# A change to a kernel

A Trainium2 kernel in Tile. Each change is traced through the code before it is run; then its result is given, and at the end why.

## The inputs

From the reference program:

~~~python
D_MODEL = 1024
BATCH = 1
SEQ = 512
DEPTH = 2
HG_HEADS = 4
HG_DIM = 64
HG_WIDTH = HG_HEADS * HG_DIM
HG_CHUNK = 64
ATT_HEADS = 4
ATT_DIM = 64
ATT_WIDTH = ATT_HEADS * ATT_DIM
IDX_HEADS = 8
IDX_DIM = 64
TOPK_MAX = 256
Q_BLOCK = 128
ROPE_THETA = 10000.0
SSM_HEADS = 8
SSM_HEADDIM = 64
SSM_WIDTH = SSM_HEADS * SSM_HEADDIM
SSM_GROUPS = 2
SSM_STATE = 128
SSM_CONV = 4
SSM_CHUNK = 128
CONV_CH = SSM_WIDTH + 2 * SSM_GROUPS * SSM_STATE
MIX_WIDTH = HG_WIDTH + ATT_WIDTH + SSM_WIDTH
IN_SPLITS = (HG_WIDTH, HG_WIDTH, HG_WIDTH, HG_WIDTH,
             ATT_WIDTH, ATT_DIM, ATT_DIM, IDX_HEADS * IDX_DIM, IDX_DIM, IDX_HEADS,
             SSM_WIDTH, CONV_CH, SSM_HEADS)
IN_WIDTH = (4 * HG_WIDTH + ATT_WIDTH + 2 * ATT_DIM + IDX_HEADS * IDX_DIM + IDX_DIM + IDX_HEADS
            + SSM_WIDTH + CONV_CH + SSM_HEADS)
D_FF = 2816
EPS = 1e-6
NEG_BIG = -1e30
kernel_name = "hybrid_hgrn2_dsa_ssd_macaron_adaln"
_drawn_inputs = setup_inputs
def setup_inputs(seed: int = 0) -> dict:
    key = jax.random.key(seed)
    ks = jax.random.split(key, 24)
    f32 = jnp.float32
    def nrm(k, shape, s):
        return jax.random.normal(k, shape, f32) * s
    x = nrm(ks[0], (BATCH, SEQ, D_MODEL), 1.0)
    c = nrm(ks[1], (BATCH, D_MODEL), 1.0)
    w_ada = nrm(ks[2], (DEPTH, D_MODEL, 9 * D_MODEL), 0.5 * D_MODEL ** -0.5)
    b_ada = nrm(ks[3], (DEPTH, 9 * D_MODEL), 0.02)
    norm_g = 1.0 + nrm(ks[4], (DEPTH, 3, D_MODEL), 0.05)
    w_ffn_gu = nrm(ks[5], (DEPTH, 2, D_MODEL, 2 * D_FF), D_MODEL ** -0.5)
    w_ffn_down = nrm(ks[6], (DEPTH, 2, D_FF, D_MODEL), D_FF ** -0.5)
    w_in = nrm(ks[7], (DEPTH, D_MODEL, IN_WIDTH), D_MODEL ** -0.5)
    w_out = nrm(ks[8], (DEPTH, MIX_WIDTH, D_MODEL), MIX_WIDTH ** -0.5)
    lb_logits = nrm(ks[9], (DEPTH, HG_WIDTH), 1.0)
    hg_norm_g = 1.0 + nrm(ks[10], (DEPTH, HG_WIDTH), 0.05)
    idx_k_norm_g = 1.0 + nrm(ks[11], (DEPTH, IDX_DIM), 0.05)
    idx_k_norm_b = nrm(ks[12], (DEPTH, IDX_DIM), 0.01)
    conv_w = nrm(ks[13], (DEPTH, SSM_CONV, CONV_CH), SSM_CONV ** -0.5)
    conv_b = nrm(ks[14], (DEPTH, CONV_CH), 0.01)
    dt0 = jnp.exp(jax.random.uniform(ks[15], (DEPTH, SSM_HEADS), f32, math.log(1e-3), math.log(1e-1)))
    dt_bias = dt0 + jnp.log(-jnp.expm1(-dt0))
    a_log = jnp.log(jax.random.uniform(ks[16], (DEPTH, SSM_HEADS), f32, 1.0, 16.0))
    d_skip = 1.0 + nrm(ks[17], (DEPTH, SSM_HEADS), 0.1)
    ssm_norm_g = 1.0 + nrm(ks[18], (DEPTH, SSM_WIDTH), 0.05)
    final_norm_g = 1.0 + nrm(ks[19], (D_MODEL,), 0.05)
    return {"x": x, "c": c, "w_ada": w_ada, "b_ada": b_ada, "norm_g": norm_g,
            "w_ffn_gu": w_ffn_gu, "w_ffn_down": w_ffn_down, "w_in": w_in, "w_out": w_out,
            "lb_logits": lb_logits, "hg_norm_g": hg_norm_g, "idx_k_norm_g": idx_k_norm_g,
            "idx_k_norm_b": idx_k_norm_b, "conv_w": conv_w, "conv_b": conv_b, "dt_bias": dt_bias,
            "a_log": a_log, "d_skip": d_skip, "ssm_norm_g": ssm_norm_g, "final_norm_g": final_norm_g}
def setup_inputs(seed=0):
    import zlib
    import numpy as np
    out = dict(_drawn_inputs(seed))
    spreads = {}
    factors = {'hg_norm_g': 7.421,
     'idx_k_norm_g': 8.0,
     'idx_k_norm_b': 8.0,
     'conv_b': 8.0,
     'd_skip': 3.173,
     'ssm_norm_g': 3.647}
    for name, (base, spread) in spreads.items():
        noise = np.random.default_rng([zlib.crc32(name.encode()), seed]).standard_normal(out[name].shape)
        drawn = base * np.exp(spread * noise) if base else spread * noise
        out[name] = __import__('jax').numpy.asarray(drawn.astype(out[name].dtype))
    for name, factor in factors.items():
        out[name] = (out[name] * factor).astype(out[name].dtype)
    return out
~~~

## The kernel

This version passes the check below. Parts that the changes do not touch are left out, as marked.

~~~python
import math
from contextlib import ExitStack
import numpy as np
import concourse.bacc as bacc
import concourse.bass as bass
import concourse.tile as tile
from concourse import mybir
from concourse.bass_utils import run_bass_kernel_spmd
F32 = mybir.dt.float32
F32R = mybir.dt.float32r
U8 = mybir.dt.uint8
AF = mybir.ActivationFunctionType
OP = mybir.AluOpType
AX = mybir.AxisListType
P = 128
D = 1024
S = 512
NF = D // P
NB = S // P
DEPTH = 2
DFF = 2816
NJ = DFF // P
EPS = 1e-6
NEG = -1e30
GONE = -3e38
TOPK = 128
IH = 8
AH = 4
SH = 8
WAHEAD = 3000
SEQ = "xwxwxwxxxxx"
WE = (1, 0, 0, 1)
KR = (3, 4)
NA = 8
ZD, ZH, ZQ, ZC, ZG = (0.18, 0.44), (0.0, 0.94), (0.15, 0.38), (0.05, 0.76), (0.73, 0.87)
SLOTS = {"H": 16, "A": 12, "B": 16, "C": 16}
WBUF = 3
NU = 18
DSPLIT = ((0, 6), (6, 11))
LEVELS = (64, 32, 16, 8, 4, 2, 1)
C_PERM, C_UP, C_LOW, C_NEG, C_COSF, C_SINF, C_COST, C_SINT, C_END = 0, 128, 256, 384, 512, 1024, 1536, 1664, 1792
V_BADA, V_NG, V_HGG, V_SSG, V_CW, V_CB, V_DS, V_END = 0, 72, 96, 98, 102, 134, 142, 146
R_KG, R_KB, R_DTB, R_ALOG, R_END = 0, 64, 128, 136, 144
def body(nc, tc, A):
    ctx = ExitStack()
    with ctx:
        pool = lambda name, bufs, **kw: ctx.enter_context(tc.tile_pool(name=name, bufs=bufs, **kw))
        cp = pool("consts", 1)
        wp = pool("weights", 4)
        ap = pool("acts", 1)
        sp = pool("small", 2)
        pm = pool("psmm", 3, space=bass.MemoryType.PSUM)
        pq = pool("pssm", 2, space=bass.MemoryType.PSUM)
        V, ACT, PE, GP = nc.vector, nc.scalar, nc.tensor, nc.gpsimd
        def act(tag, name, dt=F32, shape=(P, S)):
            return ap.tile(list(shape), dt, name=name, tag="act" + tag, bufs=SLOTS[tag])
        def mm(name, shape=(P, S)):
            return pm.tile(list(shape), F32, name=name, tag="mm")
        def sm(name, shape=(P, S)):
            return pq.tile(list(shape), F32, name=name, tag="sm", bufs=3)
        def hm(name, shape=(P, S)):
            return pq.tile(list(shape), F32, name=name, tag="hm", bufs=2)
        def blk(b):
            return slice(b * P, (b + 1) * P)
        with tc.high_priority(0):
            ident = cp.tile([P, P], F32, name="ident")
            nc.sync.dma_start(ident, A["ident"])
            cT = cp.tile([P, NF], F32, name="cT")
            nc.sync.dma_start(cT, A["cT"])
            vec = [cp.tile([P, V_END], F32, name=f"vec{l}") for l in range(DEPTH)]
            nc.sync.dma_start(vec[0], A["vecs"][0])
            X = []
            for f in range(NF):
                t = cp.tile([P, S], F32, name=f"x{f}")
                nc.sync.dma_start(t, A["xT"][:, f, :])
                X.append(t)
        cst = cp.tile([P, C_END], F32, name="cst")
        perm = cst[:, C_PERM:C_PERM + P]
        upm = cst[:, C_UP:C_UP + P]
        lowm = cst[:, C_LOW:C_LOW + P]
        negm = cst[:, C_NEG:C_NEG + P]
        cosF = cst[:, C_COSF:C_COSF + S]
        sinF = cst[:, C_SINF:C_SINF + S]
        cosT = cst[:, C_COST:C_COST + P].rearrange("p (b i) -> p b i", b=NB)
        sinT = cst[:, C_SINT:C_SINT + P].rearrange("p (b i) -> p b i", b=NB)
        fng = cp.tile([P, NF], F32, name="fng")
        masks = cp.tile([P, len(LEVELS), NB * 64], U8, name="masks")
        lbl = cp.tile([P, DEPTH, 2], F32, name="lbl")
        rows = [cp.tile([P, R_END], F32, name=f"rows{l}") for l in range(DEPTH)]
        def late_constants():
            nc.sync.dma_start(cst, A["cst"])
            nc.sync.dma_start(vec[1], A["vecs"][1])
            nc.sync.dma_start(fng, A["fng"])
            nc.sync.dma_start(lbl, A["lbl"])
            for l in range(DEPTH):
                nc.sync.dma_start(rows[l], A["rows"][l])
        ones = cp.tile([P, P], F32, name="ones")
        V.memset(ones, 1.0)
        mhalf = cp.tile([P, 16], F32, name="mhalf")
        V.memset(mhalf, -0.5)
        cond = cp.tile([P, NF], F32, name="cond")
        with tc.high_priority(0):
            ACT.activation(cond, cT, AF.Silu)
            crow = cp.tile([P, 2, S], F32, name="crow")
            for h in range(2):
# ... lines 106 to 109 left out
        lbs = cp.tile([P, DEPTH, 2, 2], F32, name="lbs")
        def lower_bounds():
            w = cp.tile([P, 4, 2], F32, name="lbw")
            e0, e1, t0 = w[:, 0], w[:, 1], w[:, 2]
            V.tensor_tensor(t0, lbl[:, 0], lbl[:, 1], op=OP.max)
            V.tensor_tensor(e0, lbl[:, 0], t0, op=OP.subtract)
            V.tensor_tensor(e1, lbl[:, 1], t0, op=OP.subtract)
# ... lines 117 to 126 left out
        mod = [cp.tile([P, NU, 4], F32, name=f"mod{l}") for l in range(DEPTH)]
        gsc = [cp.tile([P, 3, NF], F32, name=f"gsc{l}") for l in range(DEPTH)]
        gate_of = lambda l, i, f: mod[l][:, i * 6 + 4 + f // 4, f % 4:f % 4 + 1]
        shift_of = lambda l, i, f: mod[l][:, i * 6 + f // 2, 2 * (f % 2) + 1:2 * (f % 2) + 2]
        def ada(l, u, first=False):
            part = sp.tile([P, 4, 2], F32, name="adap", bufs=3)
            for q in range(8):
# ... lines 134 to 140 left out
                if first and q % 4 == 3:
                    ada_fin(l, u, part, (c - 1, c + 1))
                    yield
            if not first:
                ada_fin(l, u, part, (0, 4))
        def ada_fin(l, u, part, cs):
# ... lines 147 to 158 left out
        def ada_side(items):
            for it in items:
                if it:
                    for _ in ada(*it):
                        pass
                yield
        HS = S // 2
        half = lambda th: slice(th * HS, (th + 1) * HS)
        ssq_t = {}
        def sumsq(f, eng=GP):
            if f == 0:
                ssq_t["t"] = act("A" if eng is V else "C", "ssq")
                ACT.activation(ssq_t["t"], X[f], AF.Square)
                return
            sq = act("A" if eng is V else "C", "sq")
            ACT.activation(sq, X[f], AF.Square)
            (eng if f < NF - 1 else V).tensor_add(ssq_t["t"], ssq_t["t"], sq)
        def update(f, ps, gate, nxt, done):
            V.scalar_tensor_tensor(X[f], ps, gate, X[f], op0=OP.mult, op1=OP.add)
            if done:
                sumsq(f)
            if nxt:
                xsplit(*nxt, f)
        def rstd(bs, tag):
            n = len(bs)
            ps = tag("msps", (P, n))
            for i, b in enumerate(bs):
                PE.matmul(ps[:, i:i + 1], ssq_t["t"][:, blk(b)], ones[:, 0:1], start=True, stop=True)
            rs = sp.tile([P, n], F32, name="rs")
            V.tensor_scalar(rs, ps, 1.0 / D, EPS, op0=OP.mult, op1=OP.add)
            GP.tensor_tensor(rs, rs, mhalf[:, :n], op=OP.pow)
            return rs
        def spread_rows(rs, tag):
            n = rs.shape[-1]
            rb = tag("rsb", (P, n * P))
            for i in range(n):
                PE.transpose(rb[:, blk(i)], rs[:, i:i + 1].to_broadcast([P, P]), ident)
            return rb
        def first_tiles():
            hh = [act("H", "hhi", F32R) for f in range(NF)]
            hl = [act("H", "hlo", F32R) for f in range(NF)]
            return hh, hl
        ahead = []
        def xsplit(l, i, f):
            hi, lo = act("H", "xhi", F32R), act("H", "xlo", F32R)
            g = gsc[l][:, i, f:f + 1]
            ACT.activation(hi, X[f], AF.Copy, scale=g)
            V.scalar_tensor_tensor(lo, X[f], g, hi.bitcast(F32), op0=OP.mult, op1=OP.subtract)
            ahead.append((hi, lo))
        def lead(l, i, ws, ps):
            ts = []
            with tc.high_priority(WAHEAD):
                for wh, wl, raw in ws:
                    t = act("A", "shw", shape=(P, P))
                    V.tensor_scalar(t, raw[:, blk(0)], shift_of(l, i, 0), None, op0=OP.mult)
                    for q in range(1, NF):
# ... lines 215 to 229 left out
            sb = sp.tile([P, 2], F32, name="sb")
# ... lines 231 to 246 left out
        def weights(src, n, keep=False):
            with tc.high_priority(max(0, min(WAHEAD, tc.cur_priority - floor[0]))):
                raw = wp.tile([P, n], F32, name="wraw", tag="wraw")
                nc.sync.dma_start(raw, src)
                hi = wp.tile([P, n], F32R, name="whi", tag="whi", bufs=WBUF)
                lo = wp.tile([P, n], F32R, name="wlo", tag="wlo", bufs=WBUF)
                ACT.activation(hi, raw, AF.Copy)
                V.tensor_sub(lo, raw, hi.bitcast(F32))
            return (hi, lo, raw) if keep else (hi, lo)
        def mm3(ps, wh, wl, xh, xl, first, last):
            PE.matmul(ps, wh, xh, start=first, stop=False)
            PE.matmul(ps, wh, xl, start=False, stop=False)
            PE.matmul(ps, wl, xh, start=False, stop=last)
        floor = [0, None]
        def begin(pre):
            with tc.high_priority(0):
# ... lines 263 to 268 left out
                W = {}
                def product(k, j):
                    b = blk(k % 4)
                    for (wh, wl), ps in zip(W[j], pre[j]):
                        mm3(ps, wh[k // 4][:, b], wl[k // 4][:, b], hh[k], hl[k], k == 0, k == NF - 1)
                units = [ada(0, u, True) for u in range(4)]
                k = 0
                for step in SEQ:
                    if step == "x":
                        next(units[k // 2], None)
                        t = act("B", "ht")
                        GP.tensor_mul(t, X[k], rb)
# ... lines 281 to 287 left out
                    else:
                        j = len(W)
                        pre[j] = mm("pg"), sm("pu")
                        W[j] = [first_weights(A["wgu"][0, 0, j, g], WE[j], j > 1) for g in range(2)]
# ... lines 292 to 295 left out
        def first_weights(src, eng, big):
            raw = wp.tile([P, 1024], F32, name="wraw", tag="wraw")
            nc.sync.dma_start(raw, src)
            hi, lo = [], []
            if big:
                h = wp.tile([P, 1024], F32R, name="whi", tag="whi", bufs=WBUF)
                t = wp.tile([P, 1024], F32R, name="wlo", tag="wlo", bufs=WBUF)
# ... lines 303 to 310 left out
        def ffn(l, w, side, nxt):
# ... lines 312 to 316 left out
            else:
                pre[0] = mm("pg"), sm("pu")
                hh, hl, sb, rb = lead(l, i, [weights(A["wgu"][l, w, 0, g], 1024, True) for g in range(2)], pre[0])
            for hf in range(2):
                ah, al = [], []
                for jj in range(n):
# ... lines 323 to 325 left out
                    else:
                        pg, pu = mm("pg"), sm("pu")
                        with tc.issue_after(floor[1]):
                            wg, wu = [weights(A["wgu"][l, w, j, g], 1024) for g in range(2)]
                        for (wh, wl), ps in ((wg, pg), (wu, pu)):
                            for k in range(NF):
                                mm3(ps, wh[:, blk(k)], wl[:, blk(k)], hh[k], hl[k], k == 0, k == NF - 1)
                    a = act("C", "a")
                    if j == 0 and (l or i):
                        u = act("C", "u")
                        V.tensor_mul(a, pg, rb)
                        V.tensor_mul(u, pu, rb)
                        ACT.activation(a, a, AF.Silu, bias=sb[:, 0:1])
                        V.scalar_tensor_tensor(a, u, sb[:, 1:2], a, op0=OP.add, op1=OP.mult)
                    else:
                        ACT.activation(a, pg, AF.Silu)
                        V.tensor_mul(a, a, pu)
                    hi, lo = act("A", "ahi", F32R), act("B", "alo", F32R)
# ... lines 344 to 347 left out
                    if l == 0 and i == 0 and j == 0:
                        with tc.issue_after(floor[1]):
                            late_constants()
                    next(side, None)
                for f in range(NF):
                    pd = mm("pd")
                    ws = [weights(A["wdn"][l, w, hf, f, :, j0 * P:j1 * P], (j1 - j0) * P) for j0, j1 in DSPLIT]
                    for (wh, wl), (j0, j1) in zip(ws, DSPLIT):
                        for j in range(j0, j1):
                            mm3(pd, wh[:, blk(j - j0)], wl[:, blk(j - j0)], ah[j], al[j], j == 0, j == n - 1)
                    update(f, pd, gate_of(l, i, f), nxt if hf else None, hf)
                    next(side, None)
        def bc(t, n, m):
            return t[:, :, None].to_broadcast([P, n, m])
        def mixer(l, nxt):
            iqp = [mm("pf") for _ in range(2)]
            hh, hl, sb, rb = lead(l, 1, [weights(A["winF"][l, 2 + c], 1024, True) for c in range(2)], iqp)
            vc, rw = vec[l], rows[l]
            def fm(c):
                wh, wl = weights(A["winF"][l, c], 1024)
                ps = mm("pf")
                for k in range(NF):
                    mm3(ps, wh[:, blk(k)], wl[:, blk(k)], hh[k], hl[k], k == 0, k == NF - 1)
                return ps
            def tm_group(name, n, kc):
                pp = [mm("pt", (P, 2, n)) for _ in range(2)]
                ps = [pp[b // 2][:, b % 2] for b in range(NB)]
                ws = [weights(A[name][l, q], kc * n) for q in range(NF // kc)]
                for kk in range(NF):
                    wh, wl = ws[kk // kc]
                    k = kk % kc
                    wk = slice(k * n, (k + 1) * n)
                    for b in range(NB):
                        o = ps[b]
                        first = kk == 0 and b % 2 == 0
                        last = kk == NF - 1 and b % 2 == 1
                        g = dict(skip_group_check=True)
                        PE.matmul(o, hh[kk][:, blk(b)], wh[:, wk], start=first, stop=False, **g)
                        PE.matmul(o, hl[kk][:, blk(b)], wh[:, wk], start=False, stop=False, **g)
                        PE.matmul(o, hh[kk][:, blk(b)], wl[:, wk], start=False, stop=last, **g)
                return ps
            def rope_fm(ps, c=None):
                raw = act("A", "rraw")
                if c is None:
                    ACT.activation(raw, ps, AF.Copy)
                else:
# ... lines 394 to 403 left out
            iqr = [rope_fm(iqp[c], c) for c in range(2)]
            kx = act("A", "kx", shape=(P, 2, NB, 64))
            av = sp.tile([P, NB, 64], F32, name="av", bufs=1)
            iw = sp.tile([P, NB, IH], F32, name="iw", bufs=1)
            dtr = sp.tile([P, NB, SH], F32, name="dtr", bufs=1)
# ... lines 409 to 416 left out
            mean = sp.tile([P, NB], F32, name="lnm")
# ... lines 418 to 420 left out
            lsq = sp.tile([P, NB, 64], F32, name="lsq", bufs=1)
            ACT.activation(lsq, ik, AF.Square)
            var = sp.tile([P, NB], F32, name="lnv")
# ... lines 424 to 429 left out
            t1 = sp.tile([P, NB, 32], F32, name="rt1")
            kT = []
            for w in (1, 0):
                kr = act("A", "kr", shape=(P, NB, 2, 64))
                x1, x2 = kx[:, w, :, 0:32], kx[:, w, :, 32:64]
                o1, o2 = kr[:, :, 0, 0:32], kr[:, :, 0, 32:64]
# ... lines 436 to 451 left out
            def topk():
                for j in range(1, NB):
                    n = (j + 1) * P
                    acc = act("A", "iacc")
                    for h in range(IH):
                        pl = sm("ipl")
                        ph = slice((h % 2) * 64, (h % 2) * 64 + 64)
                        PE.matmul(pl[:, :n], iqr[h // 2][ph, blk(j)], ikT[ph, :n], start=True, stop=True)
                        rl = act("A", "irl")
                        ACT.activation(rl[:, :n], pl[:, :n], AF.Relu)
                        w = iw[:, j, h:h + 1]
                        if h == 0:
                            V.tensor_scalar(acc[:, :n], rl[:, :n], w, None, op0=OP.mult)
                        else:
                            V.scalar_tensor_tensor(acc[:, :n], rl[:, :n], w, acc[:, :n], op0=OP.mult, op1=OP.add)
                    V.tensor_tensor(acc[:, blk(j)], acc[:, blk(j)], negm, op=OP.add)
                    selb[j] = acc
                yield
                for j in range(1, NB):
                    n = (j + 1) * P
                    acc = selb[j]
                    m8 = sp.tile([P, 8], F32, name="m8")
                    for r in range(TOPK // 8):
                        V.max(m8, acc[:, :n])
                        V.match_replace(acc[:, :n], m8, acc[:, :n], GONE)
                        if r % 4 == 3:
                            yield
                    V.tensor_scalar(acc[:, :n], acc[:, :n], -2e38, NEG, op0=OP.is_gt, op1=OP.mult)
                    V.tensor_tensor(acc[:, blk(j)], acc[:, blk(j)], negm, op=OP.min)
            Yhg = [None, None]
            xbc, sg, sz = [], [], []
            aqr = []
            def queries():
                for c in range(2):
                    aqr.append(rope_fm(fm(c)))
                    yield
            def conv():
                for f in range(NF):
                    ps = fm(10 + f)
                    raw, t = act("C", "xraw"), act("C", "xbc")
                    cw = lambda i: vc[:, V_CW + i * 8 + f:V_CW + i * 8 + f + 1]
                    ACT.activation(raw, ps, AF.Copy)
                    ACT.activation(t, raw, AF.Identity, scale=cw(3), bias=vc[:, V_CB + f:V_CB + f + 1])
                    for s_ in range(1, 4):
                        V.scalar_tensor_tensor(t[:, s_:], raw[:, :S - s_], cw(3 - s_), t[:, s_:],
                                               op0=OP.mult, op1=OP.add)
                    ACT.activation(t, t, AF.Silu)
                    xbc.append(t)
                    yield
            def gates():
                pG = tm_group("winG", 256, 4)
                sg[:] = [act("C", "sg", shape=(P, 2, 256)) for _ in range(2)]
                for b in range(NB):
                    ACT.activation(sg[b // 2][:, b % 2], pG[b], AF.Silu)
                yield
                sz[:] = [act("C", "sz") for _ in range(NB)]
                for half in range(2):
                    pC = tm_group(f"winC{half}", 256, 4)
                    for b in range(NB):
                        ACT.activation(sz[b][:, half * 256:half * 256 + 256], pC[b], AF.Silu)
                    yield
            vv = []
            def hgrn():
                pH = tm_group("winV", 256, 4)
                vv[:] = [act("B", "vv", shape=(P, 2, 256)) for _ in range(2)]
                for b in range(NB):
                    ACT.activation(vv[b // 2][:, b % 2], pH[b], AF.Copy)
                yield
                kf, lf = [], []
                for f in range(2):
                    ps = fm(6 + f)
                    k_, l_ = act("B", "kf"), act("B", "lf")
                    ACT.activation(l_, ps, AF.Sigmoid)
                    ACT.activation(k_, ps, AF.Sigmoid, scale=-1.0)
                    ub = lbs[:, l, 1, f:f + 1]
                    V.tensor_scalar(l_, l_, ub, lbs[:, l, 0, f:f + 1], op0=OP.mult, op1=OP.add)
                    V.tensor_scalar(l_, l_, 1e-30, None, op0=OP.max)
                    ACT.activation(k_, k_, AF.Copy, scale=ub)
                    kf.append(k_)
                    lf.append(l_)
                for f in range(2):
                    ACT.activation(lf[f], lf[f], AF.Ln)
                yield
                q = []
                for f in range(2):
# ... lines 537 to 541 left out
                for f in range(2):
# ... lines 543 to 545 left out
                    bf.append(u)
                Asc = [[act("B", "asc", shape=(P, NB, P)) for _ in range(2)] for _ in range(2)]
                for par in range(2):
                    for f in range(2):
# ... lines 550 to 553 left out
                        V.tensor_tensor(Asc[par][f], ps, ident[:, None, :].to_broadcast([P, NB, P]), op=OP.mult)
                yield
                for li, m in enumerate(LEVELS):
                    g = S // (2 * m)
# ... lines 558 to 569 left out
                    for par in range(2):
                        ph = slice(par * 64, par * 64 + 64)
                        for f in range(2):
# ... lines 573 to 576 left out
                            V.copy_predicated(v4(Asc[par][f].rearrange("p b t -> p (b t)"))[:, :, 1],
                                              masks[:, li].rearrange("p (g m) -> p g m", m=m), v4(ps)[:, :, 1])
                    yield
                kd = [act("B", "kd", shape=(P, NB, P)) for _ in range(2)]
                for f in range(2):
                    e = act("B", "lev")
# ... lines 583 to 591 left out
                    GP.tensor_tensor(q[f], q[f], bf[f], op=OP.mult)
                yield
                St = [None, None]
                hss = sp.tile([P, NB, 4], F32, name="hss")
                for i in range(2):
                    Yhg[i] = act("B", "yhg", shape=(P, 2, 256))
                for b in range(NB):
                    po = hm("hpo", (P, 2, P))
# ... lines 600 to 608 left out
                    if b < NB - 1:
                        for f in range(2):
                            pk = hm("hps", (P, P))
                            PE.matmul(pk, kd[f][:, b], vb[:, blk(f)], start=True, stop=True)
                            sn = sp.tile([P, P], F32, name="hst", bufs=4)
# ... lines 614 to 625 left out
                    sq = sp.tile([P, 4, 64], F32, name="hsq")
                    ACT.activation(sq, o.rearrange("p (h v) -> p h v", h=4), AF.Square)
                    V.tensor_reduce(hss[:, b], sq, axis=AX.X, op=OP.add)
                yield
                hs2 = hss.rearrange("p b h -> p (b h)")
                V.tensor_scalar(hs2, hs2, 1.0 / 64, EPS, op0=OP.mult, op1=OP.add)
                GP.tensor_tensor(hs2, hs2, mhalf, op=OP.pow)
                for b in range(NB):
                    o3 = Yhg[b // 2][:, b % 2].rearrange("p (h v) -> p h v", h=4)
                    V.tensor_tensor(o3, o3, bc(hss[:, b], 4, 64), op=OP.mult)
            def zipped(*gens):
                todo = [[t0, (t1 - t0) / n, g] for g, n, t0, t1 in gens]
                while todo:
                    e = min(todo, key=lambda e: e[0])
                    e[0] += e[1]
                    if next(e[2], e) is e:
                        todo.remove(e)
            Yatt = [act("A", "yatt", shape=(P, 2, 256)) for _ in range(2)]
            def attend(j):
                n = (j + 1) * P
                po = sm("apo", (P, AH, 64))
                rsum = sp.tile([P, AH], F32, name="rsum")
                for h in range(AH):
                    ph = slice((h % 2) * 64, (h % 2) * 64 + 64)
                    pl = sm("apl")
                    PE.matmul(pl[:, :n], aqr[h // 2][ph, blk(j)], akT[ph, :n], start=True, stop=True)
                    pe = act("A", "pexp")
                    mx = sp.tile([P, 1], F32, name="amx", bufs=4)
                    bias = negm if j == 0 else selb[j][:, :n]
                    V.tensor_tensor_reduce(pe[:, :n], pl[:, :n], bias, 1.0, GONE, op0=OP.add, op1=OP.max,
                                           accum_out=mx)
                    V.tensor_scalar(mx, mx, -0.125, None, op0=OP.mult)
                    ACT.activation(pe[:, :n], pe[:, :n], AF.Exp, scale=0.125, bias=mx,
                                   accum_out=rsum[:, h:h + 1])
                    pt = sm("apt")
                    for s_ in range(j + 1):
                        PE.transpose(pt[:, blk(s_)], pe[:, blk(s_)], ident)
                    pT = act("A", "pT")
                    ACT.activation(pT[:, :n], pt[:, :n], AF.Copy)
                    for s_ in range(j + 1):
                        PE.matmul(po[:, h], pT[:, blk(s_)], av[:, s_], start=s_ == 0, stop=s_ == j)
                V.reciprocal(rsum, rsum)
                V.tensor_tensor(Yatt[j // 2][:, j % 2].rearrange("p (h v) -> p h v", h=AH), po,
                                bc(rsum, AH, 64), op=OP.mult)
            def attends():
                for j in range(NB):
                    attend(j)
                    yield
            def dsa():
                yield from topk()
                yield from attends()
            zipped((dsa(), 17, *ZD), (hgrn(), 12, *ZH), (queries(), 2, *ZQ), (conv(), 8, *ZC), (gates(), 3, *ZG))
            Yss = []
            def ssd():
                NH = NB * SH
                fl = lambda t: t.rearrange("p b h -> p (b h)")
                dt = sp.tile([P, NB, SH], F32, name="dt", bufs=1)
                V.tensor_tensor(dtr, dtr, rw[:, None, R_DTB:R_DTB + SH].to_broadcast([P, NB, SH]), op=OP.add)
                u1 = sp.tile([P, NB, SH], F32, name="spu", bufs=1)
                u2 = sp.tile([P, NB, SH], F32, name="spv", bufs=1)
                u3 = sp.tile([P, NB, SH], F32, name="spw", bufs=1)
                V.tensor_scalar(u1, dtr, 0.0, None, op0=OP.max)
                V.scalar_tensor_tensor(fl(u2), fl(u1), -2.0, fl(dtr), op0=OP.mult, op1=OP.add)
                ACT.activation(u2, u2, AF.Exp)
                V.tensor_scalar(u3, u2, 2.0, None, op0=OP.add)
                V.reciprocal(u3, u3)
# ... lines 692 to 697 left out
                V.tensor_mul(dt, dt, u2)
                V.scalar_tensor_tensor(fl(dt), fl(dt), 2.0, fl(u1), op0=OP.mult, op1=OP.add)
                am = sp.tile([P, SH], F32, name="am")
                ACT.activation(am, rw[:, R_ALOG:R_ALOG + SH], AF.Exp)
                da = sp.tile([P, NB, SH], F32, name="da", bufs=1)
                V.tensor_tensor(da, dt, am[:, None, :].to_broadcast([P, NB, SH]), op=OP.mult)
                V.tensor_scalar(da, da, -1.0, None, op0=OP.mult)
                pa = mm("pacs", (P, 3, NH))
                for i, m_ in enumerate((upm, lowm, ones)):
                    PE.matmul(pa[:, i], m_, fl(da), start=True, stop=True)
                acs = sp.tile([P, NB, SH], F32, name="acs", bufs=1)
                dec = sp.tile([P, 3, NB, SH], F32, name="dec", bufs=1)
                V.tensor_copy(fl(acs), pa[:, 0])
                ACT.activation(dec.rearrange("p i b h -> p i (b h)"), pa, AF.Exp)
                dsd = act("H", "dsd", shape=(P, 4, P))
                for f in range(4):
                    GP.tensor_scalar(dsd[:, f], ident, vc[:, V_DS + f:V_DS + f + 1], None, op0=OP.mult)
                prev = None
                sss = sp.tile([P, NB, 2], F32, name="sss")
                for b in range(NB):
                    yield
                    px = mm("pxs")
                    for f in range(4):
                        PE.transpose(px[:, blk(f)], xbc[f][:, blk(b)], ident)
                    xdt = act("H", "xdt", shape=(P, SH, 64))
                    V.tensor_tensor(xdt, px.rearrange("p (h v) -> p h v", h=SH), bc(dt[:, b], SH, 64), op=OP.mult)
                    pcb = mm("pcb", (P, 2, P))
                    for g in range(2):
                        PE.matmul(pcb[:, g], xbc[4 + g][:, blk(b)], xbc[6 + g][:, blk(b)], start=True, stop=True)
                    cbm = sp.tile([P, 2, P], F32, name="cbm")
                    V.tensor_tensor(cbm, pcb, upm[:, None, :].to_broadcast([P, 2, P]), op=OP.mult)
                    mts = []
                    for g in range(2):
                        pr = mm("prow", (P, 4, P))
                        mt = act("H", "mt", shape=(P, 4, P))
                        for r in range(4):
                            h = g * 4 + r
                            PE.transpose(pr[:, r], acs[:, b, h:h + 1].to_broadcast([P, P]), ident)
                        for r in range(4):
                            h = g * 4 + r
                            ACT.activation(mt[:, r], pr[:, r], AF.Relu, scale=-1.0, bias=acs[:, b, h:h + 1])
                        ACT.activation(mt, mt, AF.Exp, scale=-1.0)
                        V.tensor_tensor(mt, mt, cbm[:, g, None, :].to_broadcast([P, 4, P]), op=OP.mult)
                        mts.append(mt)
                    py = mm("pyd")
                    for f in range(4):
                        PE.matmul(py[:, blk(f)], xbc[f][:, blk(b)], dsd[:, f], start=True, stop=False,
                                  skip_group_check=True)
                        for h in (2 * f, 2 * f + 1):
                            PE.matmul(py[:, h * 64:(h + 1) * 64], mts[h // 4][:, h % 4], xdt[:, h], start=False,
                                      stop=True, skip_group_check=True)
                    if b:
                        yb = act("H", "yss")
                        pf = mm("pyo")
                        for g in range(2):
                            PE.matmul(pf[:, g * 256:(g + 1) * 256], xbc[6 + g][:, blk(b)],
                                      prev[:, g * 4:g * 4 + 4], start=True, stop=True)
                        y3 = yb.rearrange("p (h v) -> p h v", h=SH)
                        V.tensor_tensor(y3, pf.rearrange("p (h v) -> p h v", h=SH), bc(dec[:, 0, b], SH, 64), op=OP.mult)
                        V.tensor_add(yb, yb, py)
                        V.tensor_mul(sz[b], sz[b], yb)
                        yb = sz[b]
                    else:
                        yb = sz[b]
                        V.tensor_mul(yb, py, sz[b])
                    Yss.append(yb)
                    for g in range(2):
                        sq = sp.tile([P, 256], F32, name="ssq", bufs=1)
                        ACT.activation(sq, yb[:, g * 256:(g + 1) * 256], AF.Square, accum_out=sss[:, b, g:g + 1])
                    if b < NB - 1:
                        GP.tensor_tensor(xdt, xdt, bc(dec[:, 1, b], SH, 64), op=OP.mult)
                        pbt = mm("pbt", (P, 2, P))
                        for g in range(2):
                            PE.transpose(pbt[:, g], xbc[4 + g][:, blk(b)], ident)
                        bt = sp.tile([P, 2, P], F32, name="bt")
                        ACT.activation(bt, pbt, AF.Copy)
                        pst = mm("pst", (P, SH, 64))
                        for g in range(2):
                            PE.matmul(pst[:, g * 4:g * 4 + 4], bt[:, g], xdt[:, g * 4:g * 4 + 4], start=True, stop=True)
                        nx = act("H", "prev", shape=(P, SH, 64))
                        if b == 0:
                            ACT.activation(nx, pst, AF.Copy)
                        else:
                            GP.tensor_tensor(nx, prev, bc(dec[:, 2, b], SH, 64), op=OP.mult)
                            V.tensor_add(nx, nx, pst)
                        prev = nx
                ss2 = sss.rearrange("p b g -> p (b g)")
                V.tensor_scalar(ss2, ss2, 1.0 / 256, EPS, op0=OP.mult, op1=OP.add)
                GP.tensor_tensor(ss2, ss2, mhalf[:, :2 * NB], op=OP.pow)
                for b in range(NB):
                    for g in range(2):
                        yg = Yss[b][:, g * 256:(g + 1) * 256]
                        V.tensor_scalar(yg, yg, sss[:, b, g:g + 1], None, op0=OP.mult)
            for i in range(2):
                V.tensor_tensor(Yhg[i], Yhg[i], sg[i], op=OP.mult)
            zipped((ssd(), 1, 0, 1))
            def ycols(f, b):
                if f >= 4:
                    return Yss[b][:, blk(f - 4)]
                return (Yhg if f < 2 else Yatt)[b // 2][:, b % 2, blk(f % 2)]
            yh, yl = {}, {}
            def ysplit(f, tag):
                ps = hm("pyt")
                for b in range(NB):
                    PE.transpose(ps[:, blk(b)], ycols(f, b), ident)
                hi, lo = act(tag, "yhi", F32R), act(tag, "ylo", F32R)
                if f in (2, 3):
                    ACT.activation(hi, ps, AF.Copy)
                    V.tensor_sub(lo, ps, hi.bitcast(F32))
                else:
# ... lines 808 to 812 left out
            def project(last):
                order = (4, 5, 6, 7) if last else (0, 1, 2, 3)
                for f in range(NF):
                    if f % 2 == 0:
                        wh, wl = weights(A["wout"][l, last, f // 2], 1024)
                    ps = mm("po") if last else hm("po")
                    for i, k in enumerate(order):
                        w = blk(f % 2 * 4 + i)
                        mm3(ps, wh[:, w], wl[:, w], yh[k], yl[k], i == 0, i == 3)
                    update(f, ps, gate_of(l, 1, f), nxt if last else None, last)
# ... lines 823 to 828 left out
        U = lambda l, *r: [(l, u) for u in r]
# ... lines 830 to 835 left out
        for l in range(DEPTH):
            ffn(l, 0, ada_side(sides.get((l, 0), [])), (l, 1))
            if l == 0:
                with tc.high_priority(WAHEAD):
                    for h in range(2):
                        mraw = wp.tile([P, 4, NB * 64], F32, name="mraw", tag="wraw")
                        n = min(4, len(LEVELS) - 4 * h)
                        nc.sync.dma_start(mraw[:, :n], A["masks"][:, 4 * h:4 * h + n])
                        V.tensor_copy(masks[:, 4 * h:4 * h + n], mraw[:, :n])
                lower_bounds()
            mixer(l, (l, 2))
            ffn(l, 1, ada_side(sides.get((l, 1), [])), None if l == DEPTH - 1 else (l + 1, 0))
        for th in range(2):
            rb = spread_rows(rstd((2 * th, 2 * th + 1), sm), sm)
            for f in range(NF):
                t = act("C", "fin", shape=(P, HS))
                V.scalar_tensor_tensor(t, X[f][:, half(th)], fng[:, f:f + 1], rb, op0=OP.mult, op1=OP.mult)
                nc.sync.dma_start(A["out"][:, f, half(th)], t)
def constants():
    i = np.arange(P)
    inv = (1.0 / (np.float32(10000.0) ** (np.arange(0, 64, 2, dtype=np.float32) / np.float32(64)))).astype(np.float32)
    ang = np.arange(S, dtype=np.float32)[:, None] * inv[None, :]
    cos, sin = np.cos(ang).astype(np.float32), np.sin(ang).astype(np.float32)
    cst = np.zeros((P, C_END), np.float32)
    rot = np.where(i % 64 < 32, i + 32, i - 32)
    cst[rot, C_PERM + i] = 1.0
    cst[:, C_UP:C_UP + P] = i[:, None] <= i[None, :]
    cst[:, C_LOW:C_LOW + P] = i[:, None] > i[None, :]
    cst[:, C_NEG:C_NEG + P] = np.where(i[None, :] > i[:, None], NEG, 0.0)
    cst[:, C_COSF:C_COSF + S] = cos.T[i % 32]
    cst[:, C_SINF:C_SINF + S] = sin.T[i % 32] * np.where(i % 64 < 32, -1.0, 1.0)[:, None]
    cst[:, C_COST:C_COST + P] = cos.reshape(NB, P, 32).transpose(1, 0, 2).reshape(P, P)
    cst[:, C_SINT:C_SINT + P] = sin.reshape(NB, P, 32).transpose(1, 0, 2).reshape(P, P)
    masks = np.zeros((P, len(LEVELS), NB * 64), np.float32)
    for li, m in enumerate(LEVELS):
        t = i.reshape(-1, 2, m)[:, 1].reshape(-1)[None, :]
        s = i[:, None]
        masks[:, li] = np.tile((s // (2 * m) == t // (2 * m)) & (s % (2 * m) < m), (1, NB))
    return cst, masks
def lay_out(x, c, w_ada, b_ada, norm_g, w_ffn_gu, w_ffn_down, w_in, w_out, lb_logits, hg_norm_g,
            idx_k_norm_g, idx_k_norm_b, conv_w, conv_b, dt_bias, a_log, d_skip, ssm_norm_g, final_norm_g):
    C = np.ascontiguousarray
    fm = lambda v: v.reshape(-1, P).T
    I = {}
# ... lines 880 to 890 left out
    for l in range(DEPTH):
        vecs.append(np.concatenate(
            [ba[l], fm(norm_g[l].reshape(-1)), fm(hg_norm_g[l]), fm(ssm_norm_g[l]),
             fm(conv_w[l].reshape(-1)), fm(conv_b[l]), fm(np.repeat(d_skip[l], 64))], axis=1))
        rows.append(np.broadcast_to(np.concatenate([idx_k_norm_g[l], idx_k_norm_b[l], dt_bias[l], a_log[l]]),
                                    (P, R_END)))
    I["vecs"] = C(np.stack(vecs))
    I["rows"] = C(np.stack(rows))
    I["lbl"] = C(lb_logits.reshape(DEPTH, 2, P).transpose(2, 0, 1))
    I["fng"] = C(fm(final_norm_g))
    I["wgu"] = C(w_ffn_gu.reshape(DEPTH, 2, NF, P, 2, NJ, P).transpose(0, 1, 5, 4, 3, 2, 6)
                 .reshape(DEPTH, 2, NJ, 2, P, 1024))
    I["wdn"] = C(w_ffn_down.reshape(DEPTH, 2, 2, NJ // 2, P, NF, P).transpose(0, 1, 2, 5, 4, 3, 6)
                 .reshape(DEPTH, 2, 2, NF, P, NJ // 2 * P))
    hq, hf, hi, hg, aq, ak, av, iq, ik, iw, sz, sxbc, sdt = np.split(
        w_in, [256, 512, 768, 1024, 1280, 1344, 1408, 1920, 1984, 1992, 2504, 3528], axis=2)
    F = np.concatenate([aq, iq, hf, hq, sxbc], axis=2)
    I["winF"] = C(F.reshape(DEPTH, NF, P, 18, P).transpose(0, 3, 2, 1, 4).reshape(DEPTH, 18, P, 1024))
    def tm(parts, kc):
        w = np.concatenate(parts, axis=2)
        n = w.shape[2]
        return C(w.reshape(DEPTH, NF // kc, kc, P, n).transpose(0, 1, 3, 2, 4).reshape(DEPTH, NF // kc, P, kc * n))
    I["winV"] = tm([hi], 4)
    I["winB"] = tm([ak, av, ik, iw, sdt], 4)
    I["winG"] = tm([hg], 4)
    I["winC0"] = tm([sz[:, :, :256]], 4)
    I["winC1"] = tm([sz[:, :, 256:]], 4)
    I["wout"] = C(w_out.reshape(DEPTH, 2, 4, P, 4, 2, P).transpose(0, 1, 4, 3, 5, 2, 6).reshape(DEPTH, 2, 4, P, 1024))
    I["cst"], I["masks"] = constants()
    I["ident"] = np.eye(P, dtype=np.float32)
    return I
def build(I):
    nc = bacc.Bacc("TRN2", target_bir_lowering=False, num_devices=1)
    A = {k: nc.dram_tensor(k, v.shape, mybir.dt.from_np(v.dtype), kind="ExternalInput").ap() for k, v in I.items()}
    A["out"] = nc.dram_tensor("out", (P, NF, S), F32, kind="ExternalOutput").ap()
    with tile.TileContext(nc, schedule_with_timeline_sim=True) as tc:
        body(nc, tc, A)
    if not nc.is_finalized():
        nc.finalize()
    return nc
def kernel(**inputs):
    I = lay_out(**{k: np.asarray(v) for k, v in inputs.items()})
    nc = build(I)
    r = run_bass_kernel_spmd(nc, [I], core_ids=[0])
    out = r.results[0]["out"]
    return np.ascontiguousarray(out.transpose(1, 0, 2).reshape(D, S).T)[None]
~~~

## The check

Each version is built for the chip and then run in the instruction-level simulator with its race detector on. The run must end, and the outputs must be finite and agree with the reference within bounds. A version can fail by a data race, a semaphore race, a deadlock, NaN or inf, wrong values, a read of memory that it has not written, or a refusal by the build. The simulator fills memory that was never written with NaN and refuses most reads of bytes that still belong to an earlier tile. Tile gives a tile its slot at its first write; tiles of one tag take their slots in the order in which the code first writes them, while other ready work may be reordered; a deadlock over slots is found when the kernel is built. The race detector takes semaphore waits and drains, with what follows from them, as order. Queue order serves between TensorE's matmuls and transposes, except in the row-tile case below; on another engine it does not order a compute instruction's write after an earlier compute instruction's read, whatever the distance. It also counts as data races, when nothing orders them, two engines on one PSUM bank and 32-partition quadrant, reads included; two matmuls from different row tiles of one tiling mode into one bank and quadrant; and two Pool instructions in which different Q7 cores both read or both write the same 16 partitions, the cores being counted from each operand's start partition. A wait on an engine's compute instruction covers its earlier compute instructions. Most reads of SBUF or PSUM bytes last written under another tensor's name are refused, padding included.

## Change 1, to the kernel above

~~~diff
--- before.py
+++ after.py
@@ -33,12 +33,14 @@
 KR = (3, 4)
 NA = 8
 ZD, ZH, ZQ, ZC, ZG = (0.18, 0.44), (0.0, 0.94), (0.15, 0.38), (0.05, 0.76), (0.73, 0.87)
-SLOTS = {"H": 16, "A": 12, "B": 16, "C": 16}
+ZS = (0.75, 1.0)
+WRAW = 3
+SLOTS = {"H": 16, "A": 11, "B": 16, "C": 13, "D": 6}
 WBUF = 3
 NU = 18
 DSPLIT = ((0, 6), (6, 11))
 LEVELS = (64, 32, 16, 8, 4, 2, 1)
-C_PERM, C_UP, C_LOW, C_NEG, C_COSF, C_SINF, C_COST, C_SINT, C_END = 0, 128, 256, 384, 512, 1024, 1536, 1664, 1792
+C_UP, C_LOW, C_NEG, C_COSF, C_SINF, C_COST, C_SINT, C_END = 0, 128, 256, 384, 896, 1408, 1536, 1664
 V_BADA, V_NG, V_HGG, V_SSG, V_CW, V_CB, V_DS, V_END = 0, 72, 96, 98, 102, 134, 142, 146
 R_KG, R_KB, R_DTB, R_ALOG, R_END = 0, 64, 128, 136, 144
 def body(nc, tc, A):
@@ -46,7 +48,7 @@
     with ctx:
         pool = lambda name, bufs, **kw: ctx.enter_context(tc.tile_pool(name=name, bufs=bufs, **kw))
         cp = pool("consts", 1)
-        wp = pool("weights", 4)
+        wp = pool("weights", WRAW)
         ap = pool("acts", 1)
         sp = pool("small", 2)
         pm = pool("psmm", 3, space=bass.MemoryType.PSUM)
@@ -75,7 +77,6 @@
                 nc.sync.dma_start(t, A["xT"][:, f, :])
                 X.append(t)
         cst = cp.tile([P, C_END], F32, name="cst")
-        perm = cst[:, C_PERM:C_PERM + P]
         upm = cst[:, C_UP:C_UP + P]
         lowm = cst[:, C_LOW:C_LOW + P]
         negm = cst[:, C_NEG:C_NEG + P]
@@ -504,11 +505,13 @@
                 for b in range(NB):
                     ACT.activation(sg[b // 2][:, b % 2], pG[b], AF.Silu)
                 yield
-                sz[:] = [act("C", "sz") for _ in range(NB)]
+                zs = [act("C", "sz") for _ in range(NB)]
                 for half in range(2):
                     pC = tm_group(f"winC{half}", 256, 4)
                     for b in range(NB):
-                        ACT.activation(sz[b][:, half * 256:half * 256 + 256], pC[b], AF.Silu)
+                        ACT.activation(zs[b][:, half * 256:half * 256 + 256], pC[b], AF.Silu)
+                    if half:
+                        sz.extend(zs)
                     yield
             vv = []
             def hgrn():
@@ -638,8 +641,11 @@
                 while todo:
                     e = min(todo, key=lambda e: e[0])
                     e[0] += e[1]
-                    if next(e[2], e) is e:
+                    r = next(e[2], e)
+                    if r is e:
                         todo.remove(e)
+                    elif r == "wait":
+                        e[0] = max(e[0], min(t[0] for t in todo if t is not e) + 1e-6)
             Yatt = [act("A", "yatt", shape=(P, 2, 256)) for _ in range(2)]
             def attend(j):
                 n = (j + 1) * P
@@ -674,7 +680,6 @@
             def dsa():
                 yield from topk()
                 yield from attends()
-            zipped((dsa(), 17, *ZD), (hgrn(), 12, *ZH), (queries(), 2, *ZQ), (conv(), 8, *ZC), (gates(), 3, *ZG))
             Yss = []
             def ssd():
                 NH = NB * SH
@@ -709,17 +714,19 @@
                 dec = sp.tile([P, 3, NB, SH], F32, name="dec", bufs=1)
                 V.tensor_copy(fl(acs), pa[:, 0])
                 ACT.activation(dec.rearrange("p i b h -> p i (b h)"), pa, AF.Exp)
-                dsd = act("H", "dsd", shape=(P, 4, P))
+                dsd = act("D", "dsd", shape=(P, 4, P))
                 for f in range(4):
                     GP.tensor_scalar(dsd[:, f], ident, vc[:, V_DS + f:V_DS + f + 1], None, op0=OP.mult)
                 prev = None
                 sss = sp.tile([P, NB, 2], F32, name="sss")
+                while len(xbc) < NF:
+                    yield "wait"
                 for b in range(NB):
                     yield
                     px = mm("pxs")
                     for f in range(4):
                         PE.transpose(px[:, blk(f)], xbc[f][:, blk(b)], ident)
-                    xdt = act("H", "xdt", shape=(P, SH, 64))
+                    xdt = act("D", "xdt", shape=(P, SH, 64))
                     V.tensor_tensor(xdt, px.rearrange("p (h v) -> p h v", h=SH), bc(dt[:, b], SH, 64), op=OP.mult)
                     pcb = mm("pcb", (P, 2, P))
                     for g in range(2):
@@ -729,7 +736,7 @@
                     mts = []
                     for g in range(2):
                         pr = mm("prow", (P, 4, P))
-                        mt = act("H", "mt", shape=(P, 4, P))
+                        mt = act("D", "mt", shape=(P, 4, P))
                         for r in range(4):
                             h = g * 4 + r
                             PE.transpose(pr[:, r], acs[:, b, h:h + 1].to_broadcast([P, P]), ident)
@@ -746,8 +753,10 @@
                         for h in (2 * f, 2 * f + 1):
                             PE.matmul(py[:, h * 64:(h + 1) * 64], mts[h // 4][:, h % 4], xdt[:, h], start=False,
                                       stop=True, skip_group_check=True)
+                    while len(sz) < NB:
+                        yield "wait"
                     if b:
-                        yb = act("H", "yss")
+                        yb = act("D", "yss")
                         pf = mm("pyo")
                         for g in range(2):
                             PE.matmul(pf[:, g * 256:(g + 1) * 256], xbc[6 + g][:, blk(b)],
@@ -774,7 +783,7 @@
                         pst = mm("pst", (P, SH, 64))
                         for g in range(2):
                             PE.matmul(pst[:, g * 4:g * 4 + 4], bt[:, g], xdt[:, g * 4:g * 4 + 4], start=True, stop=True)
-                        nx = act("H", "prev", shape=(P, SH, 64))
+                        nx = act("D", "prev", shape=(P, SH, 64))
                         if b == 0:
                             ACT.activation(nx, pst, AF.Copy)
                         else:
@@ -788,9 +797,10 @@
                     for g in range(2):
                         yg = Yss[b][:, g * 256:(g + 1) * 256]
                         V.tensor_scalar(yg, yg, sss[:, b, g:g + 1], None, op0=OP.mult)
+            zipped((dsa(), 17, *ZD), (hgrn(), 12, *ZH), (queries(), 2, *ZQ), (conv(), 8, *ZC), (gates(), 3, *ZG),
+                   (ssd(), 5, *ZS))
             for i in range(2):
                 V.tensor_tensor(Yhg[i], Yhg[i], sg[i], op=OP.mult)
-            zipped((ssd(), 1, 0, 1))
             def ycols(f, b):
                 if f >= 4:
                     return Yss[b][:, blk(f - 4)]
@@ -857,8 +867,6 @@
     ang = np.arange(S, dtype=np.float32)[:, None] * inv[None, :]
     cos, sin = np.cos(ang).astype(np.float32), np.sin(ang).astype(np.float32)
     cst = np.zeros((P, C_END), np.float32)
-    rot = np.where(i % 64 < 32, i + 32, i - 32)
-    cst[rot, C_PERM + i] = 1.0
     cst[:, C_UP:C_UP + P] = i[:, None] <= i[None, :]
     cst[:, C_LOW:C_LOW + P] = i[:, None] > i[None, :]
     cst[:, C_NEG:C_NEG + P] = np.where(i[None, :] > i[:, None], NEG, 0.0)
~~~

### Trace

1. Hunks in order.
- Constants: `ZS` and `WRAW = 3` are new. `SLOTS` goes from H16/A12/B16/C16 to H16/A11/B16/C13/D6. `C_PERM` goes and `C_END` falls from 1792 to 1664.
- `wp` defaults to 3 buffers instead of 4 (tag `wraw`).
- The `perm` view is removed.
- `gates`: the `sz` tiles are built in `zs` and published by `sz.extend(zs)` after half 1.
- `zipped` handles a yielded `"wait"`.
- The first `zipped` call moves below `ssd`, which joins it as `(ssd(), 5, *ZS)`.
- `dsd`, `xdt`, `mt`, `yss` and `prev` move from tag actH to actD. Two wait loops appear in `ssd`.
- The separate `zipped((ssd(), 1, 0, 1))` goes. The host drops the permutation columns.

2. Space. Activation slots go from 60 to 62, each 512 fp32 = 2048 bytes per partition: +4096. `wraw` loses one 1024-element fp32 buffer: -4096. `cst` loses 128 floats: -512. The net is -512 bytes, so SBUF does not grow. PSUM tags are unchanged.

3. Constant offsets. UP 0..128, LOW 128..256, NEG 256..384, COSF 384..896, SINF 896..1408, COST 1408..1536, SINT 1536..1664. Each width matches its view (128 or 512), and host and kernel share the names. `i` is still defined for the remaining host lines. Does anything still name `perm`? No printed line does. Part of `rope_fm` is left out, so its use there cannot be excluded from the print.

4. Order of the generators. `conv` steps by 0.71/8 = 0.08875 from 0.05, so its eighth call, which appends `xbc[7]`, falls at 0.671. `gates` steps by 0.0467 from 0.73: `sg` at 0.73, half 0 at 0.777, half 1 at 0.823. `ssd` steps by 0.05 from 0.75. At 0.75 it computes `dt`, `acs`, `dec` and `dsd`, finds `len(xbc)` = 8 and yields in block 0. At 0.80 it runs block 0 up to `py`, finds `len(sz)` = 0 and yields `"wait"`. Its key is already 0.85, so `max` changes nothing much. At 0.823 `sz` gets four tiles. At 0.85 `ssd` continues and multiplies `py` by `sz[0]`. Could `min` see an empty list? At the only wait `gates` is still in `todo`, so no. `sz` is extended once per `mixer` call, and `Yss` is defined before the moved call. The later `ycols` reads `Yss` after `zipped` has run `ssd` out.

5. Tag actC, 13 slots. Long-lived tiles: eight `xbc`, two `sg`, four `sz`, fourteen in all. Is that a deadlock? The `xraw` tiles free after their taps. With 8 + 2 + 3 = 13 taken, the fourth `sz` tile waits at its first write, `ACT.activation(zs[b][:, ...], pC[b], AF.Silu)` with b = 3, half 0. What can free a slot? `xbc` lasts until block 3 of `ssd`, which follows. But `sg` is last read by `V.tensor_tensor(Yhg[i], Yhg[i], sg[i], op=OP.mult)`. That multiply needs `hgrn` and `sg` only, not `ssd`, although it is written after the `zipped` call. Other ready work may be reordered, so it can run while `sz[3]` waits.

6. Does `hgrn` itself depend on what is stuck? Its calls come at 0.0783 apart: the seven levels end by 0.705, before `gates`. Left for 0.783, 0.862 and 0.94 are `kd`, the state loop and the normalisation. The printed PSUM there is `hm` (`hpo`, `hps`), a tag of its own with two buffers. Tiles come from B and the `small` pool. Some lines are left out, but no printed line there takes an `mm` or actC tile. So `Yhg` can be finished, `sg` released, and `sz[3]` written.

7. PSUM tag mm, three buffers, during that delay. First-write order: the two half-0 banks, `pxs`, `pcb`, two `prow`, `pyd`, then the two half-1 banks. The second half-0 bank is held until `sz[3]` has a slot. `pxs`, `pcb` and `prow` are freed one by one by VectorE or ScalarE readers, and `pyd` then holds a second buffer. The first half-1 bank takes the third. The second half-1 bank waits for the half-0 bank, thus for `sg`, which step 6 frees independently. Without the delay `pyd` plus two half-1 banks is exactly three, and those banks do not need `pyd`. From block 1 `pyd` and `pyo` need two together, with both gate groups evacuated. No cycle results.

8. Tag actD, six slots. Block 1 first writes, with `dsd` and the old `prev` live: `xdt`, `mt`, `mt`, `yss`, making six. The next `prev` is a seventh, but both `mt` tiles end with the `py` matmuls, written earlier, so a slot opens. `yss` ends at `V.tensor_mul(sz[b], sz[b], yb)`. Block 2's `xdt` comes after, when block 1's `xdt`, `mt` and `yss` tiles have ended. The pattern repeats, and block 3 writes no `prev`.

9. Tag actA, 11 slots. The FFN keeps `ahi` for 11 j's: exactly 11, with `alo` in B. Half 1's first `ahi` waits for half 0's down products, which do not depend on it. In `topk`, counting four query tiles, two key tiles and one `aqr` gives 7 at most in the printed picture. For j = 3 come `acc`1, `acc`2, `irl` and `acc`3: 11, and the first `irl` ends when `acc` is written. Tight, but it closes. `ada` and `first_weights` have unseen lines, so any tile they take from A or C cannot be counted.

10. `wraw` with three. `lead` keeps two raw tiles, read by its `shw` products, and one stays for others. `tm_group` and `DSPLIT` use two sets, and the raw tile ends after the split into `whi` and `wlo`. No printed group needs four raw tiles at once.

11. Values and hazards. `zs` is fully written by halves 0 and 1 in columns 0..256 and 256..512, before `ssd` reads it. `py` crosses a yield, but its bank stays its own until released. The group inside it opens and completes before that yield. Per the Trainium skill on PSUM, a `first_mm` clears written-bits over a whole bank, on the 32-partition quadrants that the matmul writes. The new interleaving puts other tiles in other banks, so `py` is not disturbed. Operands keep engine and memory, and Pool still touches only SBUF.

12. Forecast. The riskiest new access is the first write of `sz[3]` with 13 actC slots. The multiply of `Yhg` by `sg` closes it, as it can run ahead of `ssd`. Residual risk is a build deadlock over slots, or a use of `perm`, in unseen lines. No printed line fails, so a pass is expected.

Verdict before the run: it passes the check (chance of passing: 73 in 100).

### Result

The version passed the check.

## Why change 1 passed

A near version was refused by the build:

~~~text
ValueError: Not enough space for pool "small" with 14.21875 kb per partition, max_allocated=0 in MemoryType.SB. There was 11.28125 kb per partition left
  Pool allocated at kernel.py:49
  line 941, in kernel: nc = build(I)
  line 935, in build: body(nc, tc, A)
  line 48, in body: with ctx:
~~~

From that version to this one:

~~~diff
--- before.py
+++ after.py
@@ -36,5 +36,5 @@
 ZS = (0.75, 1.0)
 WRAW = 3
-SLOTS = {"H": 16, "A": 12, "B": 16, "C": 14, "D": 6}
+SLOTS = {"H": 16, "A": 11, "B": 16, "C": 13, "D": 6}
 WBUF = 3
 NU = 18
~~~

The change moves five `ssd` names to a new tag with `"D": 6`, so it must find room for them. The rule is a total from the code, with its limit in the near version's message. Each activation slot is 512 fp32, 2048 bytes per partition. The near version, with `"A": 12` and `"C": 14`, held 64 slots. Its last-placed pool "small" needed 14.21875 kb and found 11.28125, so it was 2.9375 kb short. Its only difference is two slots, 4 kb. With `"A": 11` and `"C": 13` there are 62, leaving 15.28125 kb, 1.0625 kb to spare. Against the earlier kernel's 60 slots, two more cost 4096 bytes, `WRAW = 3` returns 4096, and the smaller `C_END` returns 512.

The cuts could instead have deadlocked. Tag C has 14 long-lived tiles (eight `xbc`, two `sg`, four `sz`) for 13 slots. `sz[3]` must wait for `sg`, whose last reader is `V.tensor_tensor(Yhg[i], Yhg[i], sg[i], op=OP.mult)`. By the printed lines that multiply needs `hgrn` and `gates` but not `ssd`, and it takes no new tile, so it can run ahead. The run shows that no deadlock followed; which tile waited is not shown.

On a chip. No chip run of this version is shown, and a pass in the simulator leaves that open.

The trace in hindsight. The forecast was right. Step 2 decided the space question: 62 slots against 60, one `wraw` buffer fewer and 128 constants fewer do give a net -512 bytes. Steps 5 to 7 decided the slot question through `sg` and `sz[3]`. Recounted, the 14 tiles, the generator times 0.671, 0.777 and 0.823, and the 11 `ahi` tiles hold. One clause of step 7 is too narrow: the second half-1 bank need not wait for `sg`, since ScalarE can empty the first half-1 bank into `sz[0]` and `sz[1]`, which have slots, and that bank can then be reused; its conclusion that no cycle results stands. Steps 3, 6 and 9 left doubts on unseen lines: a use of `perm` in `rope_fm`, extra tiles in `hgrn`, and extra tiles from `ada` or `first_weights`. The pass settles that none of these stops the build or the simulated run.

To carry over. When a change adds a tile tag and pays for it by cutting others, add up slots times bytes over all pools against the space left. Then, for each cut tag with more long-lived tiles than slots, find the last reader that frees one and check that it does not depend on the waiting tile.
